# A change to a kernel

A Trainium2 kernel in raw Bass. Each change is traced through the code before it is run; then its result is given, and at the end why.

## The inputs

From the reference program:

~~~python
D_MODEL = 1024
BATCH = 1
SEQ = 256
DEPTH = 2
HEAD_DIM = 64
MOBA_HEADS = 8
MOBA_BLOCK = 256
MOBA_TOPK = 3
MOBA_Q_CHUNK = 32
SSM_D_INNER = D_MODEL
SSM_HEADDIM = 64
SSM_HEADS = SSM_D_INNER // SSM_HEADDIM
SSM_GROUPS = 4
SSM_STATE = 128
SSM_CONV = 4
SSM_CHUNK = 128
DT_MIN = 0.001
DT_MAX = 0.1
A_INIT_MAX = 16.0
DIL_HEADS = D_MODEL // HEAD_DIM
DIL_BRANCHES = ((128, 1), (512, 4), (2048, 16))
DIL_BLOCK = 128
REL_BUCKETS = 32
REL_MAX_DIST = 2048
REL_HEADS = max(MOBA_HEADS, DIL_HEADS)
FFN_DENSE = 2816
N_EXPERTS = 8
MOE_TOPK = 2
FFN_EXPERT = 3584
DEEPNORM_ALPHA = (2.0 * DEPTH) ** 0.25
DEEPNORM_BETA = (8.0 * DEPTH) ** -0.25
LN_EPS = 1e-5
RMS_EPS = 1e-5
N_EVEN = (DEPTH + 1) // 2
N_ODD = DEPTH // 2
MOBA_W = MOBA_HEADS * HEAD_DIM
SSM_BC = SSM_GROUPS * SSM_STATE
SSM_XBC = SSM_D_INNER + 2 * SSM_BC
EVEN_SPLITS = (MOBA_W, 2 * MOBA_W, 3 * MOBA_W, 3 * MOBA_W + SSM_D_INNER, 3 * MOBA_W + SSM_D_INNER + SSM_XBC)
EVEN_MIX = MOBA_W + SSM_D_INNER
~~~

The reference program's inputs, by name, type and shape:

~~~text
x: float32 [1, 256, 1024]
rel_bias: float32 [32, 16]
ln_mix_g: float32 [2, 1024]
ln_mix_b: float32 [2, 1024]
ln_ffn_g: float32 [2, 1024]
ln_ffn_b: float32 [2, 1024]
even_w_in: float32 [1, 1024, 4624]
even_conv_w: float32 [1, 4, 2048]
even_conv_b: float32 [1, 2048]
even_dt_bias: float32 [1, 16]
even_A_log: float32 [1, 16]
even_D: float32 [1, 16]
even_norm_g: float32 [1, 1024]
even_w_out: float32 [1, 1536, 1024]
ffn_w_in: float32 [1, 1024, 5632]
ffn_w_down: float32 [1, 2816, 1024]
odd_w_qkv: float32 [1, 1024, 3072]
odd_w_out: float32 [1, 1024, 1024]
moe_router: float32 [1, 1024, 8]
moe_w_in: float32 [1, 8, 1024, 7168]
moe_w_down: float32 [1, 8, 3584, 1024]
~~~

## The kernel

This version passes the check below. Parts that the changes do not touch are left out, as marked.

~~~python
import math
from contextlib import ExitStack, contextmanager
import numpy as np
import concourse.bass as bass
from concourse import mybir
F32 = mybir.dt.float32
F32R = mybir.dt.float32r
BF16 = mybir.dt.bfloat16
ALU = mybir.AluOpType
ACT = mybir.ActivationFunctionType
AX_X = mybir.AxisListType.X
P = 128
SEQ = 256
D = 1024
TT = SEQ // P
KC = D // P
HD = 64
EH = 8
OH = 16
SH = 16
# ... lines 21 to 24 left out
NE = 8
FE = 3584
BUCKETS = 32
# ... lines 28 to 31 left out
RAW = 6
# ... lines 33 to 38 left out
C_W = 784
def shape_constants():
# ... lines 41 to 50 left out
    hot = np.zeros((BUCKETS + 1, 2, 512), np.float32)
# ... lines 52 to 60 left out
        hot[BUCKETS, 1, col] = math.log(seen) / QSCALE if seen else MASKED
    return c, hot
class Tally:
# ... lines 64 to 66 left out
    def at(self, back=0):
        v = self.n - back
        for i, k in self.loops:
            v = i * k + v
        return v
# ... lines 72 to 77 left out
def rounds(eng, count, steps):
    first = {t: t.n for t in steps}
# ... lines 80 to 91 left out
def trunk(nc, x, rel_bias, ln_mix_g, ln_mix_b, ln_ffn_g, ln_ffn_b, even_w_in, even_conv_w,
# ... lines 93 to 95 left out
    with ExitStack() as ctx:
        def sb(name, shape, dt=F32):
            return ctx.enter_context(nc.sbuf_tensor(name, shape, dt))
        def sem(name):
            return ctx.enter_context(nc.semaphore(name))
# ... lines 101 to 103 left out
        t_hi = sb("t_hi", [P, 12 * SEQ], F32R)
        t_lo = sb("t_lo", [P, 12 * SEQ], F32R)
        aT_hi = sb("aT_hi", [P, 512], F32R)
        aT_lo = sb("aT_lo", [P, 512], F32R)
        xn = sb("xn", [P, TT, D])
        con = sb("con", [P, C_W])
        zt = sb("zt", [P, 512], BF16)
        arena = sb("arena", [P, 17200])
        rel33 = sb("rel33", [BUCKETS + 1, OH])
        pcol = sb("pcol", [P, 80])
        w_dt = sb("w_dt", [P, KC, SH])
        hpar = sb("hpar", [P, 3, SH])
        dts = sb("dts", [P, 8, TT * SH])
        acs = sb("acs", [P, TT, SH])
# ... lines 118 to 125 left out
        rout = sb("rout", [P, KC, NE])
# ... lines 127 to 134 left out
        ident = con[:, C_ID:C_ID + P]
        upper = con[:, C_UP:C_UP + P]
        upper_ones = con[:, C_UP:C_UP + 2 * P]
        ones = con[:, C_ONE:C_ONE + P]
# ... lines 139 to 149 left out
        hot = arena[0:BUCKETS + 1, 12336:12336 + 1024].rearrange("p (l s) -> p l s", l=2)
        crow = arena[0:80, 16432:16560]
        tbs = arena[0:OH, 13360:14384].rearrange("p (l s) -> p l s", l=2)
# ... lines 153 to 161 left out
        F_o = area(0, OH * SEQ).rearrange("p (h s) -> p h s", h=OH)
        qz_o = area(4096, OH * SEQ).rearrange("p (h s) -> p h s", h=OH)
# ... lines 164 to 166 left out
        mix_o = area(4096, TT * D).rearrange("p (t c) -> p t c", t=TT)
        a_sb = area(14336, 512)
        s_sb = area(14848, 512)
        acc = area(0, TT * D).rearrange("p (t c) -> p t c", t=TT)
        Pm = area(2048, TT * P).rearrange("p (t j) -> p t j", t=TT)
# ... lines 172 to 177 stand in the diff
        mT_lo = t_lo[:, :].rearrange("p (c s) -> p c s", c=12)
        xg_hi = t_hi[:, 0:D].rearrange("p (c j) -> p c j", c=KC)
        xg_lo = t_lo[:, 0:D].rearrange("p (c j) -> p c j", c=KC)
        ps = ctx.enter_context(nc.psum_tensor("ps", [P, 8, 512], F32))
        table = nc.dram_tensor("bias_by_distance", [2, OH, 512], F32, kind="Internal").ap()
        raw_in = [sem(f"raw_in{i}") for i in range(RAW)]
        hi_done = sem("hi_done")
# ... lines 185 to 190 stand in the diff
        tab_sb = sem("tab_sb")
        tab_out = sem("tab_out")
        F_in = sem("F_in")
        tr_ps = sem("tr_ps")
        tr_hi = sem("tr_hi")
        tr_lo = sem("tr_lo")
        proj_ps = sem("proj_ps")
# ... lines 198 to 203 stand in the diff
        acs_ps = sem("acs_ps")
        acs_sb = sem("acs_sb")
        s_ps = sem("s_ps")
        neg_max = sem("neg_max")
        p_sb = sem("p_sb")
# ... lines 209 to 248 left out
        sc_add = sem("sc_add")
        zeroed = sem("zeroed")
        done = sem("done")
# ... lines 252 to 266 left out
        def _(sp):
            unit = Tally()
            def load(src, chunks):
                slot = unit.n % RAW
                if unit.started(RAW - 1) and (unit.loops or unit.n >= RAW):
                    sp.wait_ge(lo_done, unit.at(RAW - 1))
# ... lines 273 to 278 stand in the diff
                    load(w_in[:, 4 * half:4 * half + 4, c0:c0 + 512], 4)
            w_o = even_w_out[0].rearrange("(k p) n -> p k n", p=P)
            for u in range(6):
                load(w_o[:, 2 * u:2 * u + 2, :], 2)
            f_in = ffn_w_in[0].rearrange("(k p) n -> p k n", p=P)
            f_dn = ffn_w_down[0].rearrange("(k p) n -> p k n", p=P)
            def ffn_in(c):
                load(f_in[:, :, bass.ds(c, 256)], KC)
                load(f_in[:, :, bass.ds(c + FFN, 256)], KC)
            ffn_in(0)
            with rounds(sp, (FFN_STEPS - 1) // 2, {unit: 6}) as i:
# ... lines 290 to 310 left out
            def all_experts():
                with rounds(sp, NE, {unit: 42}) as e:
                    up_block(e, 0)
                    up_block(e, FE)
                    with rounds(sp, FE_STEPS - 1, {unit: 6}) as f:
# ... lines 316 to 320 left out
            sp.wait_ge(rt_dve, 4)
            with sp.If(sp.value_load(runs[0:1, 0:1], min_val=NE, max_val=NE * ROUNDS) > NE):
                all_experts()
            sp.wait_ge(x_new, 4 * TT)
            sp.dma_start(out[0].rearrange("(t p) c -> p t c", p=P), xn[:, :, :]).then_inc(done, 16)
            sp.wait_ge(done, 16)
        @block.gpsimd
# ... lines 328 to 335 stand in the diff
            pool.dma_start(hot, hot_in[:, :, :]).then_inc(con_in, 16)
            pool.dma_start(crow[0:64, :], even_conv_w[0].rearrange("k (c p) -> (k c) p", p=P)).then_inc(con_in, 16)
            pool.dma_start(crow[64:80, :], even_conv_b[0].rearrange("(c p) -> c p", p=P)).then_inc(con_in, 16)
            pool.dma_start(w_dt[:, :, :], even_w_in[0].rearrange("(k p) n -> p k n", p=P)[:, :, 4608:4624]).then_inc(con_in, 16)
            for n, src in enumerate((even_dt_bias, even_A_log, even_D)):
                pool.dma_start(hpar[:, n, :], everywhere(src[0], SH)).then_inc(con_in, 16)
            pool.memset(qz_e, 0.0).then_inc(set_up, 1)
            pool.memset(xp, 0.0).then_inc(set_up, 1)
            pool.memset(zt[:, :], 0.0).then_inc(set_up, 1)
            pool.wait_ge(tab_sb, 2)
            pool.dma_start(table.rearrange("l h s -> h l s"), tbs).then_inc(tab_out, 16)
            pool.wait_ge(tab_out, 16)
            pool.dma_start(F_e, bass.AP(table.tensor, table.offset, [[1, P], [512, EH], [1, SEQ]])).then_inc(F_in, 16)
            pool.wait_ge(att_sb, 2)
            pool.dma_start(normg, everywhere(even_norm_g[0], D)).then_inc(par_in, 16)
            pool.wait_ge(mix_sb, 1)
            pool.dma_start(F_o, bass.AP(table.tensor, table.offset + OH * 512, [[1, P], [512, OH], [1, SEQ]])).then_inc(F_in, 16)
            pool.memset(qz_o, 0.0).then_inc(set_up, 1)
# ... lines 354 to 356 left out
            pool.dma_start(rout[:, :, :], moe_router[0].rearrange("(k p) e -> p k e", p=P)).then_inc(con_in, 16)
# ... lines 358 to 362 left out
        def _(act):
            unit = Tally()
            def hi():
                n = unit.n
                turn = 16 * (n // RAW + 1)
                for i, k in unit.loops:
                    turn = i * (16 * k // RAW) + turn
                act.wait_ge(raw_in[n % RAW], turn)
                if unit.loops or n >= CUT:
                    act.wait_ge(w_used, unit.at(CUT - 1))
# ... lines 373 to 379 left out
            def project_evac(n):
# ... lines 381 to 383 left out
                for b in range(2):
                    src = ps[:, 2 * (n % 2) + b, :]
                    if kind == "z":
                        act.activation(zs[:, b, c0 - 1536:c0 - 1024], src, ACT.Silu).then_inc(proj_sb, 1)
                    elif kind == "v":
                        at = c0 - (1024 if even else 2048)
                        act.activation((v_e if even else v_o)[:, b, at:at + 512], src, ACT.Copy).then_inc(proj_sb, 1)
                    elif kind == "k":
                        at = (c0 - (512 if even else 1024)) // P + 2 * b
                        act.activation((kT_e if even else kT_o)[:, at:at + 2, :], src.rearrange("p (c s) -> p c s", c=2), ACT.Copy).then_inc(proj_sb, 1)
                    elif kind == "x":
                        at = (c0 - 2560) // P + 2 * b
                        act.activation(xp[:, at:at + 2, CONV - 1:], src.rearrange("p (c s) -> p c s", c=2), ACT.Copy).then_inc(proj_sb, 1)
                    else:
                        if b == 0:
                            act.wait_ge(set_up, 4 if even else 5)
                        h0 = 2 * (c0 // P + 2 * b)
                        q = qz_e if even else qz_o
                        for s in range(2):
                            rows = slice(HD * s, HD * s + HD)
                            act.activation(q[rows, h0 + s:h0 + s + 3:2, :], src[rows, :].rearrange("p (c s) -> p c s", c=2), ACT.Copy).then_inc(proj_sb, 1)
# ... lines 405 to 408 left out
            def attention(heads, work, first):
                p = work[:, 0:1024].rearrange("p (b s) -> p b s", b=2)
                for g, (t, hs) in enumerate(groups(heads)):
                    act.wait_ge(neg_max, first + g + 1)
                    if g >= 2:
                        act.wait_ge(pT_ps, first + g - 1)
                    w = 512 // len(hs)
                    for m, h in enumerate(hs):
                        act.activation(p[:, g % 2, m * w:(m + 1) * w], ps[:, g % 2, m * w:(m + 1) * w], ACT.Exp,
# ... lines 418 to 423 left out
            for n, (kind, _) in enumerate(EVEN):
                hi()
                hi()
                if n >= 1:
# ... lines 428 to 443 stand in the diff
            for b in range(4):
                act.wait_ge(xs_ps, b + 1)
                act.activation(xs[:, b // 2, 512 * (b % 2):512 * (b % 2) + 512], ps[:, b, :], ACT.Copy).then_inc(xs_sb, 1)
            for h in range(SH):
# ... lines 448 to 450 left out
                act.activation(decay[:, h % 2, :], tmpd[:, h % 2, :], ACT.Exp).then_inc(dec_sb, 1)
            act.wait_ge(dt_dve, 5)
            act.activation(gss[:, 1, :], gss[:, 0, :], ACT.Sqrt).then_inc(dt_act, 1)
# ... lines 454 to 460 left out
            def ffn_silu():
                act.wait_ge(h_ps, h_c.up())
                if a_c.started():
                    act.wait_ge(a_dve, a_c.at())
                a_c.up()
                act.activation(s_sb, ps[:, 4, :], ACT.Silu).then_inc(s_act, 1)
            def ffn_hi(first=False):
                act.wait_ge(a_dve, a_c.at())
                if not first:
                    act.wait_ge(w_used, unit.at(1))
                act.activation(aT_hi[:, :], a_sb, ACT.Copy).then_inc(aT_h, 1)
            def turned():
                act.wait_ge(aT_ps, t_c.up())
                act.activation(aT_hi[:, :], ps[:, 2, :], ACT.Copy).then_inc(aT_h, 1)
# ... lines 475 to 504 left out
            act.activation(l1[:, 5, :], l1[:, 4, :], ACT.Exp).then_inc(rt_act, 1)
# ... lines 506 to 514 left out
            def silu():
                act.wait_ge(h_ps, h_c.up())
                act.wait_ge(a_dve, a_c.at())
# ... lines 518 to 545 left out
        def _(dve):
# ... lines 547 to 549 left out
            def mine(ins):
                ins.then_inc(own_sem[0], 1)
                own.up()
            def settle():
                dve.wait_ge(own_sem[0], own.at())
# ... lines 555 to 566 left out
            def conv(j):
# ... lines 568 to 570 left out
                for k in range(1, CONV):
                    settle()
                    for c in range(4 * j, 4 * j + 4):
                        ins = dve.scalar_tensor_tensor(out=cv[:, c, :], in0=xp[:, c, k:k + SEQ], scalar=pcol[:, 16 * k + c:16 * k + c + 1],
                                                       in1=cv[:, c, :], op0=ALU.mult, op1=ALU.add)
                        if k == CONV - 1 and c == 4 * j + 3:
                            ins.then_inc(conv_raw, 1)
                        else:
                            mine(ins)
            def attention(heads, work, first, banks):
                pT = work[:, 1024:2048].rearrange("p (b s) -> p b s", b=2)
                gs = groups(heads)
                def maxima(g):
                    t, hs = gs[g]
                    dve.wait_ge(s_ps, first + g + 1)
# ... lines 586 to 589 left out
                    dve.tensor_scalar(rneg[:, g % 2, 0:len(hs)], rmx[:, g % 2, 0:len(hs)], -QSCALE, None, ALU.mult).then_inc(neg_max, 1)
                def turned(g):
                    dve.wait_ge(pT_ps, first + g + 1)
                    if g >= 2:
                        dve.wait_ge(pv_ps, first + g - 1)
# ... lines 595 to 608 left out
                dve.wait_ge(pv_ps, first + len(gs))
                mix = mix_e if heads == EH else mix_o
                for t in range(TT):
                    for half in range(heads // 8):
                        dve.tensor_tensor(mix[:, t, 512 * half:512 * half + 512].rearrange("p (h c) -> p h c", h=8),
                                          ps[:, banks + t * (heads // 8) + half, :].rearrange("p (h c) -> p h c", h=8),
                                          rinv[:, t, 8 * half:8 * half + 8].rearrange("p (h o) -> p h o", o=1).to_broadcast([P, 8, HD]),
                                          ALU.mult).then_inc(att_sb, 1)
            def layer_norm(n, parts):
# ... lines 618 to 620 left out
                for t in range(TT):
                    for half in range(2):
                        cols = slice(512 * half, 512 * half + 512)
                        mine(dve.scalar_tensor_tensor(out=xn[:, t, cols], in0=xn[:, t, cols], scalar=ALPHA, in1=parts(t, half),
                                                      op0=ALU.mult, op1=ALU.add))
                settle()
                for t in range(TT):
                    for half in range(2):
                        mine(dve.bn_stats(stat[:, t, half, :], xn[:, t, 512 * half:512 * half + 512]))
# ... lines 630 to 633 left out
                dve.tensor_scalar(rstd[:, :, 0], mv[:, :, 1], EPS, None, ALU.add).then_inc(ln_var, 1)
                dve.wait_ge(ln_sd, n + 1)
                mine(dve.reciprocal(rstd[:, :, 2], rstd[:, :, 1]))
                settle()
                for t in range(TT):
                    mine(dve.tensor_scalar(xn[:, t, :], xn[:, t, :], mv[:, t, 0:1], rstd[:, t, 2:3], ALU.subtract, ALU.mult))
                settle()
                dve.wait_ge(par_in, 16 * (3 + 2 * n))
                for t in range(TT):
                    mine(dve.tensor_tensor(xn[:, t, :], xn[:, t, :], gb[:, 0, :], ALU.mult))
                settle()
# ... lines 645 to 702 stand in the diff
            for t in range(TT):
                dve.wait_ge(xs_sb, 2 * t + 2)
                dve.tensor_tensor(xdt[:, t, :].rearrange("p (h c) -> p h c", h=SH), xs[:, t, :].rearrange("p (h c) -> p h c", h=SH),
                                  per_head(dts[:, 0, SH * t:SH * t + SH]), ALU.mult).then_inc(xdt_sb, 1)
            dve.wait_ge(xdt_sb, 2)
            for t in range(TT):
                mine(dve.tensor_tensor(xs[:, t, :].rearrange("p (h c) -> p h c", h=SH), xs[:, t, :].rearrange("p (h c) -> p h c", h=SH),
                                       per_head(hpar[:, 2, :]), ALU.mult))
            def differences(h):
# ... lines 712 to 715 left out
                dve.tensor_scalar(tmpd[:, h % 2, 0:256], ps[:, b, 0:256], acs[:, 0, h:h + 1], 0.0, ALU.subtract, ALU.min).then_inc(seg_sb, 1)
                dve.tensor_scalar(tmpd[:, h % 2, 256:384], ps[:, b, 128:256], acs[:, 1, h:h + 1], 0.0, ALU.subtract, ALU.min).then_inc(seg_sb, 1)
            def masked_cb(g):
# ... lines 719 to 722 left out
                dve.tensor_tensor(cbm[:, g % 2, 0:128], ps[:, b, 0:128], upper, ALU.mult).then_inc(cb_sb, 1)
                dve.tensor_copy(cbm[:, g % 2, 128:256], ps[:, b, 128:256]).then_inc(cb_sb, 1)
                dve.tensor_tensor(cbm[:, g % 2, 256:384], ps[:, b, 256:384], upper, ALU.mult).then_inc(cb_sb, 1)
            differences(0)
            for h in range(SH):
                if h % 4 == 0:
                    masked_cb(h // 4)
                if h + 1 < SH:
# ... lines 731 to 733 left out
                dve.tensor_tensor(decay[:, h % 2, :], decay[:, h % 2, :], cbm[:, (h // 4) % 2, :], ALU.mult).then_inc(m_sb, 1)
            dve.wait_ge(y_ps, SH)
            settle()
            for t in range(TT):
                for half in range(2):
                    cols = slice(512 + 512 * half, 1024 + 512 * half)
                    mine(dve.tensor_tensor(mix_e[:, t, cols], ps[:, 2 * t + half, :], xs[:, t, 512 * half:512 * half + 512], ALU.add))
            settle()
            for t in range(TT):
                mine(dve.tensor_tensor(mix_e[:, t, 512:1536], mix_e[:, t, 512:1536], zs[:, t, :], ALU.mult))
            settle()
            gw = D // SG
            for t in range(TT):
                mine(dve.tensor_tensor(xs[:, t, :], mix_e[:, t, 512:1536], mix_e[:, t, 512:1536], ALU.mult))
            settle()
            mine(dve.tensor_reduce(gss[:, 2, :], xs.rearrange("p t (g c) -> p (t g) c", g=SG), AX_X, ALU.add))
            settle()
            dve.tensor_scalar(gss[:, 0, :], gss[:, 2, :], 1.0 / gw, EPS, ALU.mult, ALU.add).then_inc(dt_dve, 2)
            dve.wait_ge(dt_act, 4)
            mine(dve.reciprocal(gss[:, 2, :], gss[:, 1, :]))
            settle()
            for t in range(TT):
                y = mix_e[:, t, 512:1536].rearrange("p (g c) -> p g c", g=SG)
                mine(dve.tensor_tensor(y, y, gss[:, 2, SG * t:SG * t + SG].rearrange("p (g o) -> p g o", o=1).to_broadcast([P, SG, gw]), ALU.mult))
            settle()
            dve.wait_ge(par_in, 16)
            mine(dve.tensor_tensor(mix_e[:, 0, 512:1536], mix_e[:, 0, 512:1536], normg, ALU.mult))
            mine(dve.tensor_tensor(mix_e[:, 1, 512:1536], mix_e[:, 1, 512:1536], normg, ALU.mult))
            settle()
            dve.tensor_copy(rtm[:, 0, :], rneg[:, 0, :]).then_inc(mix_sb, 1)
            transposed_lo(1)
            for _ in range(3):
                lo()
            dve.wait_ge(wout_ps, 1)
# ... lines 768 to 773 stand in the diff
                dve.wait_ge(h_ps, h_c.up())
                dve.tensor_tensor(a_sb, s_sb, ps[:, 5, :], ALU.mult).then_inc(a_dve, 1)
            def act_lo(src):
                dve.wait_ge(aT_h, t_c.up())
                dve.tensor_tensor(aT_lo[:, :], src, aT_hi[:, :].bitcast(F32), ALU.subtract).then_inc(aT_l, 1)
# ... lines 779 to 797 left out
            attention(OH, work_o, len(groups(EH)), 4)
# ... lines 799 to 829 left out
            dve.tensor_tensor(l1[:, 4, :], l1[:, 1, :], l1[:, 0, :], ALU.subtract).then_inc(rt_dve, 1)
# ... lines 831 to 854 left out
            dve.tensor_scalar(runs[:, :], l1[0:1, 0, 1:2], float(NE), None, ALU.add).then_inc(rt_dve, 1)
            dve.wait_ge(rt_dve, 4)
            def select():
                for t in range(TT):
                    dve.tensor_scalar(Pm[:, t, :], jrow, rot[:, 0, t:t + 1], None, ALU.is_equal).then_inc(pm_sb, 1)
# ... lines 860 to 866 left out
            ga_c, y_c, sc_c, mt_c, sa_c = Tally(), Tally(), Tally(), Tally(), Tally()
            def gathered():
                for b in range(2):
                    dve.wait_ge(xg_h, ga_c.up())
                    dve.tensor_tensor(xg_lo[:, 4 * b:4 * b + 4, :].rearrange("p c j -> p (c j)"), ps[:, 6 + b, :],
                                      xg_hi[:, 4 * b:4 * b + 4, :].rearrange("p c j -> p (c j)").bitcast(F32), ALU.subtract).then_inc(xg_l, 1)
            def out_parts():
                dve.wait_ge(yh, y_c.up(2))
                for b in range(2):
                    dve.scalar_tensor_tensor(out=y_lo[:, 512 * b:512 * b + 512], in0=ps[:, 4 + b, :], scalar=cj[:, 0:1],
                                             in1=y_hi[:, 512 * b:512 * b + 512].bitcast(F32), op0=ALU.mult, op1=ALU.subtract).then_inc(yl, 1)
            def add_back():
                for t in range(TT):
                    for half in range(2):
                        dve.wait_ge(sc_ps, sc_c.up())
                        a = acc[:, t, 512 * half:512 * half + 512]
                        dve.tensor_tensor(a, a, ps[:, SC_BANKS[2 * t + half], :], ALU.add).then_inc(sc_add, 1)
            def gate():
                dve.wait_ge(s_act, s_c.up())
                dve.wait_ge(h_ps, h_c.up(2))
                dve.tensor_tensor(a_sb, s_sb, ps[:, 1, :], ALU.mult).then_inc(a_dve, 1)
# ... lines 888 to 893 left out
            n_runs = dve.value_load(runs[0:1, 0:1], min_val=NE, max_val=NE * ROUNDS)
            with rounds(dve, n_runs, {unit: 42, s_c: FE_STEPS, h_c: 2 * FE_STEPS, t_c: FE_STEPS, ga_c: 2, y_c: 2, sc_c: 4, mt_c: 1, own: 4}):
                lo()
                lo()
# ... lines 898 to 907 stand in the diff
                dve.tensor_copy(cj[:, :], ps[:, 3, SEQ:SEQ + 1]).then_inc(pmT_sb, 1)
                turn_round()
                select()
                with rounds(dve, FE_STEPS - 1, {unit: 6, s_c: 1, h_c: 2, t_c: 1}):
# ... lines 912 to 922 left out
            add_back()
            dve.wait_ge(sc_add, n_runs * 4 + 4)
            layer_norm(3, lambda t, half: acc[:, t, 512 * half:512 * half + 512])
        @block.tensor
        def _(pe):
            unit = Tally()
            def arrive():
                slot = unit.n % CUT
                unit.up()
                pe.wait_ge(lo_done, unit.at())
                return slot
            def mm(o, a, b, start=False):
                return pe.matmul(o, a, b, start=start, stop=True, skip_group_check=True)
            def mm3(o, a_hi, a_lo, b_hi, b_lo, start=False):
                mm(o, a_hi, b_hi, start)
                mm(o, a_hi, b_lo)
                return mm(o, a_lo, b_hi)
            def turn_parts(n, src):
                for j, b in enumerate(TR_BANKS[n]):
                    if j >= 4:
                        pe.wait_ge(tr_lo, TR_BEFORE[n] + j - 3)
                    for c in range(2):
                        for t in range(TT):
                            col = (2 * j + c) * P
                            ins = pe.transpose(ps[:, b, c * SEQ + t * P:c * SEQ + t * P + P], src[:, t, col:col + P], ident)
                    ins.then_inc(tr_ps, 1)
            def project(n):
# ... lines 950 to 953 left out
                for half in range(2):
                    slot = arrive()
                    w = [a[:, slot, :].rearrange("p (k n) -> p k n", k=4) for a in (w_hi, w_lo)]
                    for j in range(4 if kind in TRANSPOSED else 2):
                        for k in range(4):
                            kc = 4 * half + k
                            if kind in TRANSPOSED:
                                o = ps[:, b0 + j // 2, (j % 2) * SEQ:(j % 2) * SEQ + SEQ]
                                cols = slice(j * P, j * P + P)
                                ins = mm3(o, w[0][:, k, cols], w[1][:, k, cols], xT_hi[:, kc, :], xT_lo[:, kc, :],
                                          start=(kc == 0 and j % 2 == 0))
                            else:
                                toks = slice(j * P, j * P + P)
                                ins = mm3(ps[:, b0 + j, :], xT_hi[:, kc, toks], xT_lo[:, kc, toks], w[0][:, k, :], w[1][:, k, :], start=(kc == 0))
                    ins.then_inc(w_used, 1)
                mm(ps[:, b0, 0:2], zt[:, 0:P], zt[:, 0:2]).then_inc(proj_ps, 1)
            def attention(heads, first, work, banks):
# ... lines 971 to 981 left out
                def logits(g):
# ... lines 983 to 988 left out
                    for m, h in enumerate(hs):
                        ins = mm(o[:, m * w:(m + 1) * w], q[:, h, t * P:t * P + P], k[:, h // 2, 0:w])
                    ins.then_inc(s_ps, 1)
                def turn(g):
                    pe.wait_ge(p_sb, exps[g])
                    if g >= 2:
                        pe.wait_ge(pT_sb, first + g - 1)
                    for j in range(4):
                        ins = pe.transpose(ps[:, 2 + g % 2, j * P:j * P + P], p[:, g % 2, j * P:j * P + P], ident)
                    ins.then_inc(pT_ps, 1)
                def values(g):
                    t, hs = gs[g]
                    pe.wait_ge(pT_sb, first + g + 1)
                    for m, h in enumerate(hs):
                        b = banks + t * (heads // 8) + h // 8
                        for kc in range(t + 1):
                            j = m * (t + 1) + kc
                            ins = mm(ps[:, b, (h % 8) * HD:(h % 8) * HD + HD], pT[:, g % 2, j * P:j * P + P],
                                     v[:, kc, h * HD:h * HD + HD], start=(h % 8 == 0 and kc == 0))
                    ins.then_inc(pv_ps, 1)
                logits(0)
                for g in range(len(gs)):
                    if g + 1 < len(gs):
                        logits(g + 1)
                    turn(g)
# ... lines 1014 to 1016 left out
            def project_out(n, chunks, banks):
                for _ in range(chunks // 2):
                    slot = arrive()
                    w = [a[:, slot, :].rearrange("p (k n) -> p k n", k=2) for a in (w_hi, w_lo)]
                    for k in range(2):
                        kc = project_out.kc
                        project_out.kc += 1
                        for t in range(TT):
                            for half in range(2):
                                cols = slice(512 * half, 512 * half + 512)
                                toks = slice(t * P, t * P + P)
                                ins = mm3(ps[:, banks + 2 * t + half, :], mT_hi[:, kc, toks], mT_lo[:, kc, toks], w[0][:, k, cols], w[1][:, k, cols],
# ... lines 1029 to 1054 stand in the diff
            pe.wait_ge(conv_act, 4)
            pe.wait_ge(pT_sb, len(groups(EH)))
            for b in range(4):
                for c in range(4):
                    ins = pe.transpose(ps[:, b, c * P:c * P + P], cv[:, 4 * (b % 2) + c, (b // 2) * P:(b // 2) * P + P], ident)
                ins.then_inc(xs_ps, 1)
            pe.wait_ge(acs_sb, 1)
            pe.wait_ge(att_sb, 2)
            def sums(h):
# ... lines 1064 to 1066 left out
                mm(ps[:, b, 0:256], dts[:, 1, h:h + 1].to_broadcast([P, P]), upper_ones, start=True)
                mm(ps[:, b, 128:256], dts[:, 1, SH + h:SH + h + 1].to_broadcast([P, P]), upper).then_inc(seg_ps, 1)
            def group_cb(g):
# ... lines 1070 to 1072 left out
                mm(ps[:, 6 + g % 2, 0:256], B[:, 0:P], C, start=True)
                mm(ps[:, 6 + g % 2, 256:384], B[:, P:SEQ], C[:, P:SEQ]).then_inc(cb_ps, 1)
# ... lines 1075 to 1077 left out
            for h in range(SH):
# ... lines 1079 to 1089 left out
                mm(ps[:, 2 + h // 8, col:col + HD], M[:, 2 * P:3 * P], xh[1]).then_inc(y_ps, 1)
# ... lines 1091 to 1103 left out
            def ffn_up():
                if a_c.started():
                    pe.wait_ge(a_dve, a_c.at())
                a_c.up()
                for bank in (4, 5):
                    slot = arrive()
                    w = [a[:, slot, :].rearrange("p (k n) -> p k n", k=KC) for a in (w_hi, w_lo)]
                    for j in range(2):
                        cols = slice(j * P, j * P + P)
                        for kc in range(KC):
                            ins = mm3(ps[:, bank, j * SEQ:j * SEQ + SEQ], w[0][:, kc, cols], w[1][:, kc, cols], xT_hi[:, kc, :], xT_lo[:, kc, :],
                                      start=(j == 0 and kc == 0))
                    ins.then_inc(w_used, 1)
                mm(ps[:, 4, 0:2], zt[:, 0:P], zt[:, 0:2]).then_inc(h_ps, 1)
            def ffn_down():
# ... lines 1119 to 1121 left out
                for k in range(2):
                    for t in range(TT):
                        toks = slice(k * SEQ + t * P, k * SEQ + t * P + P)
                        for half in range(2):
                            cols = slice(512 * half, 512 * half + 512)
                            ins = mm3(ps[:, 2 * t + half, :], aT_hi[:, toks], aT_lo[:, toks], w[0][:, k, cols], w[1][:, k, cols])
                ins.then_inc(w_used, 1)
# ... lines 1129 to 1134 left out
            mm(ps[:, 0, 0:2], zt[:, 0:P], zt[:, 0:2]).then_inc(wout_ps, 1)
            pe.wait_ge(x_new, 2 * TT)
            turn_parts(3, xn)
# ... lines 1138 to 1142 left out
            attention(OH, len(groups(EH)), work_o, 4)
            pe.wait_ge(att_sb, 2 + 4)
            turn_parts(4, mix_o)
            pe.wait_ge(tr_lo, TR_BEFORE[5])
            project_out.kc = 0
            project_out(2, 8, 4)
# ... lines 1149 to 1160 stand in the diff
            mm(ps[:, 5, NE:2 * NE], ones, lg[:, 7, 0:NE])
            mm(ps[:, 5, NE:2 * NE], strict, lg[:, 7, NE:2 * NE])
            mm(ps[:, 5, 2 * NE:3 * NE], ones, lg[:, 7, 0:NE])
            mm(ps[:, 5, 2 * NE:3 * NE], ones, lg[:, 7, NE:2 * NE]).then_inc(rt_ps, 1)
            pm_c, xg_c, y_c, pt_c, sa_c, se_c = Tally(), Tally(), Tally(), Tally(), Tally(), Tally()
            def gather():
                pe.wait_ge(pm_sb, pm_c.up(2))
                for b in range(2):
                    for c in range(4):
                        kc = 4 * b + c
                        for t in range(TT):
                            ins = mm(ps[:, 6 + b, c * P:c * P + P], xn[:, t, kc * P:kc * P + P], Pm[:, t, :], start=(t == 0))
                    ins.then_inc(ga_ps, 1)
            def up(bank):
                for half in range(2):
                    slot = arrive()
                    w = [a[:, slot, :].rearrange("p (k n) -> p k n", k=4) for a in (w_hi, w_lo)]
                    for k in range(4):
                        kc = 4 * half + k
                        ins = mm3(ps[:, bank, :], xg_hi[:, kc, :], xg_lo[:, kc, :], w[0][:, k, :], w[1][:, k, :], start=(kc == 0))
                    ins.then_inc(w_used, 1)
                mm(ps[:, bank, 0:2], zt[:, 0:P], zt[:, 0:2]).then_inc(h_ps, 1)
            def turn():
                pe.wait_ge(a_dve, a_c.at())
                for c in range(4):
                    ins = pe.transpose(ps[:, 2, c * P:c * P + P], a_sb[:, c * P:c * P + P], ident)
                ins.then_inc(aT_ps, 1)
            def down():
                pe.wait_ge(aT_l, t_c.up())
                for u in range(2):
                    slot = arrive()
                    w = [a[:, slot, :].rearrange("p (k n) -> p k n", k=2) for a in (w_hi, w_lo)]
                    for k in range(2):
                        rows = slice((2 * u + k) * P, (2 * u + k) * P + P)
                        for half in range(2):
                            cols = slice(512 * half, 512 * half + 512)
                            ins = mm3(ps[:, 4 + half, :], aT_hi[:, rows], aT_lo[:, rows], w[0][:, k, cols], w[1][:, k, cols])
                    ins.then_inc(w_used, 1)
            def scatter():
                pe.wait_ge(yl, y_c.up(2))
# ... lines 1201 to 1216 stand in the diff
            mm(ps[:, 5, :], zt[:, 0:P], zt[:, :], start=True).then_inc(down_ps, 1)
            gather()
# ... lines 1219 to 1235 stand in the diff
                    turn()
                pe.wait_ge(pmT_sb, pt_c.up(2))
                gather()
# ... lines 1239 to 1245 stand in the diff
_OUTS = [((1, SEQ, D), "float32")]
def kernel(**inputs):
    import numpy as _np
    import concourse.bacc as _bacc
    from concourse import mybir as _mybir
# ... lines 1251 to 1254 left out
    named += list(zip(("const", "hot"), shape_constants()))
# ... lines 1256 to 1263 left out
~~~

## The check

Each version is built for the chip and then run in the instruction-level simulator with its race detector on. The run must end, and the outputs must be finite and agree with the reference within bounds. A version can fail by a data race, a semaphore race, a deadlock, NaN or inf, wrong values, a read of memory that it has not written, or a refusal by the build. The simulator fills memory that was never written with NaN and refuses most reads of bytes that still belong to an earlier tile.

## Change 1, to the kernel above

~~~diff
--- before.py
+++ after.py
@@ -172,6 +172,8 @@
         y_hi = t_hi[:, 1024:2048]
         y_lo = t_lo[:, 1024:2048]
         PmT = t_hi[:, 2048:2048 + SEQ]
+        r_hi = t_hi[:, 2304:2304 + KC * NE]
+        r_lo = t_lo[:, 2304:2304 + KC * NE]
         xT_hi = t_hi[:, 0:KC * SEQ].rearrange("p (c s) -> p c s", c=KC)
         xT_lo = t_lo[:, 0:KC * SEQ].rearrange("p (c s) -> p c s", c=KC)
         mT_hi = t_hi[:, :].rearrange("p (c s) -> p c s", c=12)
@@ -185,6 +187,7 @@
         lo_done = sem("lo_done")
         w_used = sem("w_used")
         con_in = sem("con_in")
+        x_in = sem("x_in")
         par_in = sem("par_in")
         set_up = sem("set_up")
         tab_ps = sem("tab_ps")
@@ -198,6 +201,8 @@
         proj_sb = sem("proj_sb")
         conv_raw = sem("conv_raw")
         conv_act = sem("conv_act")
+        wdt_cut = sem("wdt_cut")
+        rout_cut = sem("rout_cut")
         dt_ps = sem("dt_ps")
         dt_dve = sem("dt_dve")
         dt_act = sem("dt_act")
@@ -273,6 +278,8 @@
                 dst = raw[:, slot, :].rearrange("p (k n) -> p k n", k=chunks)
                 sp.dma_start(dst, src).then_inc(raw_in[slot], 16)
                 unit.up()
+            sp.dma_start(con[:, :], const_in[:, :]).then_inc(x_in, 16)
+            sp.dma_start(xn[:, :, :], x[0].rearrange("(t p) c -> p t c", p=P)).then_inc(x_in, 16)
             w_in = even_w_in[0].rearrange("(k p) n -> p k n", p=P)
             for _, c0 in EVEN:
                 for half in range(2):
@@ -328,8 +335,6 @@
         def _(pool):
             def everywhere(src, n):
                 return bass.AP(src.tensor, src.offset, [[0, P], [1, n]])
-            pool.dma_start(con[:, :], const_in[:, :]).then_inc(con_in, 16)
-            pool.dma_start(xn[:, :, :], x[0].rearrange("(t p) c -> p t c", p=P)).then_inc(con_in, 16)
             pool.memset(rel33[:, :], 1.0).then_inc(set_up, 1)
             pool.wait_ge(set_up, 1)
             pool.dma_start(rel33[0:BUCKETS, :], rel_bias[:, :]).then_inc(con_in, 16)
@@ -428,16 +433,18 @@
                     if n == 6:
                         act.wait_ge(set_up, 4)
                     project_evac(n - 1)
+                if n == 3:
+                    act.wait_ge(dt_dve, 1)
+                    act.activation(dts[:, 2, :], dts[:, 1, :], ACT.Exp).then_inc(dt_act, 1)
+                    act.activation(hpar[:, 1, :], hpar[:, 1, :], ACT.Exp).then_inc(dt_act, 1)
+                if n == 4:
+                    act.wait_ge(dt_dve, 2)
+                    act.activation(dts[:, 4, :], dts[:, 3, :], ACT.Ln).then_inc(dt_act, 1)
                 if n >= 8:
                     silu_conv(n - 8)
             project_evac(len(EVEN) - 1)
             for j in range(1, 4):
                 silu_conv(j)
-            act.wait_ge(dt_dve, 1)
-            act.activation(dts[:, 2, :], dts[:, 1, :], ACT.Exp).then_inc(dt_act, 1)
-            act.activation(hpar[:, 1, :], hpar[:, 1, :], ACT.Exp).then_inc(dt_act, 1)
-            act.wait_ge(dt_dve, 2)
-            act.activation(dts[:, 4, :], dts[:, 3, :], ACT.Ln).then_inc(dt_act, 1)
             attention(EH, work_e, 0)
             for _ in range(CUT):
                 hi()
@@ -645,58 +652,74 @@
                 for t in range(TT):
                     dve.tensor_tensor(xn[:, t, :], xn[:, t, :], gb[:, 1, :], ALU.add).then_inc(x_new, 1)
             EXPS_EVEN = sum(len(hs) for _, hs in groups(EH))
-            dve.wait_ge(tab_ps, 1)
-            dve.tensor_copy(tbs, ps[0:OH, 0:2, :]).then_inc(tab_sb, 1)
-            dve.tensor_copy(pcol[:, :], ps[:, 2, 0:80]).then_inc(tab_sb, 1)
+            def softplus_a():
+                dve.wait_ge(dt_ps, 1)
+                mine(dve.tensor_tensor(dts[:, 0, :].rearrange("p (t h) -> p t h", t=TT), ps[:, 4, 0:TT * SH].rearrange("p (t h) -> p t h", t=TT),
+                                       hpar[:, 0:1, :].to_broadcast([P, TT, SH]), ALU.add))
+                settle()
+                mine(dve.tensor_scalar(dts[:, 1, :], dts[:, 0, :], -1.0, None, ALU.mult))
+                settle()
+                dve.tensor_tensor(dts[:, 1, :], dts[:, 0, :], dts[:, 1, :], ALU.min).then_inc(dt_dve, 1)
+            def softplus_b():
+                dve.wait_ge(dt_act, 2)
+                dve.tensor_scalar(dts[:, 3, :], dts[:, 2, :], 1.0, None, ALU.add).then_inc(dt_dve, 1)
+            def softplus_c():
+                dve.wait_ge(dt_dve, 2)
+                mine(dve.tensor_scalar(dts[:, 5, :], dts[:, 3, :], 1.0, None, ALU.subtract))
+                settle()
+                mine(dve.tensor_scalar(dts[:, 6, :], dts[:, 5, :], 0.0, None, ALU.is_equal))
+                mine(dve.tensor_scalar(dts[:, 5, :], dts[:, 5, :], 1e-30, None, ALU.max))
+                settle()
+                mine(dve.reciprocal(dts[:, 7, :], dts[:, 5, :]))
+                mine(dve.tensor_tensor(dts[:, 6, :], dts[:, 6, :], dts[:, 2, :], ALU.mult))
+                settle()
+                mine(dve.tensor_tensor(dts[:, 7, :], dts[:, 7, :], dts[:, 2, :], ALU.mult))
+                settle()
+                dve.wait_ge(dt_act, 3)
+                mine(dve.tensor_tensor(dts[:, 7, :], dts[:, 7, :], dts[:, 4, :], ALU.mult))
+                settle()
+                mine(dve.tensor_tensor(dts[:, 7, :], dts[:, 7, :], dts[:, 6, :], ALU.add))
+                settle()
+                mine(dve.tensor_scalar(dts[:, 0, :], dts[:, 0, :], 0.0, None, ALU.max))
+                settle()
+                mine(dve.tensor_tensor(dts[:, 0, :], dts[:, 0, :], dts[:, 7, :], ALU.add))
+                settle()
+                mine(dve.tensor_tensor(dts[:, 1, :].rearrange("p (t h) -> p t h", t=TT), dts[:, 0, :].rearrange("p (t h) -> p t h", t=TT),
+                                       hpar[:, 1:2, :].to_broadcast([P, TT, SH]), ALU.mult))
+                settle()
+                dve.tensor_scalar(dts[:, 1, :], dts[:, 1, :], -1.0, None, ALU.mult).then_inc(dt_dve, 1)
+            def small_parts(src, at_hi, at_lo, done):
+                dve.tensor_copy(at_hi, src).then_inc(done, 1)
+                dve.wait_ge(done, 1)
+                dve.tensor_tensor(at_lo, src, at_hi.bitcast(F32), ALU.subtract).then_inc(done, 1)
             transposed_lo(0)
             for n in range(len(EVEN)):
                 lo()
                 lo()
+                if n == 0:
+                    dve.wait_ge(con_in, 128)
+                    small_parts(w_dt[:, :, :].rearrange("p k h -> p (k h)"), aT_hi[:, 0:KC * SH], aT_lo[:, 0:KC * SH], wdt_cut)
+                if n == 2:
+                    dve.wait_ge(tab_ps, 1)
+                    dve.tensor_copy(tbs, ps[0:OH, 6:8, :]).then_inc(tab_sb, 1)
+                    dve.tensor_copy(pcol[:, :], ps[:, 5, 0:80]).then_inc(tab_sb, 1)
+                if n == 3:
+                    softplus_a()
+                if n == 4:
+                    softplus_b()
+                if n == 5:
+                    softplus_c()
                 if n >= 7:
                     if n == 7:
                         dve.wait_ge(tab_sb, 2)
+                        dve.wait_ge(acs_ps, 1)
+                        dve.tensor_copy(acs[:, :, :].rearrange("p t h -> p (t h)"), ps[:, 5, 0:TT * SH]).then_inc(acs_sb, 1)
                     conv(n - 7)
             conv(2)
             conv(3)
-            dve.wait_ge(dt_ps, 1)
-            dve.wait_ge(con_in, 160)
-            mine(dve.tensor_tensor(dts[:, 0, :].rearrange("p (t h) -> p t h", t=TT), ps[:, 4, 0:TT * SH].rearrange("p (t h) -> p t h", t=TT),
-                                   hpar[:, 0:1, :].to_broadcast([P, TT, SH]), ALU.add))
-            settle()
-            mine(dve.tensor_scalar(dts[:, 1, :], dts[:, 0, :], -1.0, None, ALU.mult))
-            settle()
-            dve.tensor_tensor(dts[:, 1, :], dts[:, 0, :], dts[:, 1, :], ALU.min).then_inc(dt_dve, 1)
-            dve.wait_ge(dt_act, 2)
-            dve.tensor_scalar(dts[:, 3, :], dts[:, 2, :], 1.0, None, ALU.add).then_inc(dt_dve, 1)
-            dve.wait_ge(dt_dve, 2)
-            mine(dve.tensor_scalar(dts[:, 5, :], dts[:, 3, :], 1.0, None, ALU.subtract))
-            settle()
-            mine(dve.tensor_scalar(dts[:, 6, :], dts[:, 5, :], 0.0, None, ALU.is_equal))
-            mine(dve.tensor_scalar(dts[:, 5, :], dts[:, 5, :], 1e-30, None, ALU.max))
-            settle()
-            mine(dve.reciprocal(dts[:, 7, :], dts[:, 5, :]))
-            mine(dve.tensor_tensor(dts[:, 6, :], dts[:, 6, :], dts[:, 2, :], ALU.mult))
-            settle()
-            mine(dve.tensor_tensor(dts[:, 7, :], dts[:, 7, :], dts[:, 2, :], ALU.mult))
-            settle()
-            dve.wait_ge(dt_act, 3)
-            mine(dve.tensor_tensor(dts[:, 7, :], dts[:, 7, :], dts[:, 4, :], ALU.mult))
-            settle()
-            mine(dve.tensor_tensor(dts[:, 7, :], dts[:, 7, :], dts[:, 6, :], ALU.add))
-            settle()
-            mine(dve.tensor_scalar(dts[:, 0, :], dts[:, 0, :], 0.0, None, ALU.max))
-            settle()
-            mine(dve.tensor_tensor(dts[:, 0, :], dts[:, 0, :], dts[:, 7, :], ALU.add))
-            settle()
-            mine(dve.tensor_tensor(dts[:, 1, :].rearrange("p (t h) -> p t h", t=TT), dts[:, 0, :].rearrange("p (t h) -> p t h", t=TT),
-                                   hpar[:, 1:2, :].to_broadcast([P, TT, SH]), ALU.mult))
-            settle()
-            dve.tensor_scalar(dts[:, 1, :], dts[:, 1, :], -1.0, None, ALU.mult).then_inc(dt_dve, 1)
             attention(EH, work_e, 0, 6)
             for _ in range(CUT):
                 lo()
-            dve.wait_ge(acs_ps, 1)
-            dve.tensor_copy(acs[:, :, :].rearrange("p t h -> p (t h)"), ps[:, 5, 0:TT * SH]).then_inc(acs_sb, 1)
             dve.wait_ge(acs_sb, 1)
             def per_head(a):
                 return a.rearrange("p (h o) -> p h o", o=1).to_broadcast([P, SH, HD])
@@ -768,6 +791,8 @@
             layer_norm(0, lambda t, half: ps[:, OUT_BANKS[0] + 2 * t + half, :])
             lo()
             transposed_lo(2)
+            dve.wait_ge(con_in, 144)
+            small_parts(rout[:, :, :].rearrange("p k e -> p (k e)"), r_hi, r_lo, rout_cut)
             h_c, s_c, t_c = Tally(), Tally(), Tally()
             def ffn_gate():
                 dve.wait_ge(s_act, s_c.up())
@@ -898,10 +923,10 @@
                 out_parts()
                 lo()
                 lo()
+                add_back()
                 lo()
                 gate()
                 lo()
-                add_back()
                 act_lo(ps[:, 2, :])
                 dve.wait_ge(pmT_ps, mt_c.up())
                 dve.tensor_copy(PmT, ps[:, 3, 0:SEQ]).then_inc(pmT_sb, 1)
@@ -1029,26 +1054,36 @@
                                           start=(kc == 0))
                     ins.then_inc(w_used, 1)
                 mm(ps[:, banks, 0:2], zt[:, 0:P], zt[:, 0:2]).then_inc(wout_ps, 1)
-            pe.wait_ge(con_in, 160)
-            for l in range(2):
-                mm(ps[0:OH, l, :], rel33[:, :], hot[:, l, :], start=True)
-            pe.transpose(ps[:, 2, 0:80], crow, ident[0:80, 0:80]).then_inc(tab_ps, 1)
+            def tables():
+                pe.wait_ge(con_in, 128)
+                pe.wait_ge(set_up, 1)
+                for l in range(2):
+                    mm(ps[0:OH, 6 + l, :], rel33[:, :], hot[:, l, :], start=True)
+                pe.transpose(ps[:, 5, 0:80], crow, ident[0:80, 0:80]).then_inc(tab_ps, 1)
+                pe.wait_ge(wdt_cut, 2)
+                w = [a[:, 0:KC * SH].rearrange("p (k h) -> p k h", k=KC) for a in (aT_hi, aT_lo)]
+                for t in range(TT):
+                    for kc in range(KC):
+                        toks = slice(t * P, t * P + P)
+                        ins = mm3(ps[:, 4, t * SH:t * SH + SH], xT_hi[:, kc, toks], xT_lo[:, kc, toks], w[0][:, kc, :], w[1][:, kc, :],
+                                  start=(t == 0 and kc == 0))
+                ins.then_inc(dt_ps, 1)
+            def running_sums():
+                pe.wait_ge(dt_dve, 3)
+                mm(ps[:, 5, 0:SH], upper, dts[:, 1, 0:SH], start=True)
+                mm(ps[:, 5, SH:2 * SH], ones, dts[:, 1, 0:SH])
+                mm(ps[:, 5, SH:2 * SH], upper, dts[:, 1, SH:2 * SH]).then_inc(acs_ps, 1)
+            pe.wait_ge(x_in, 32)
             turn_parts(0, xn)
-            pe.wait_ge(tab_sb, 2)
-            pe.wait_ge(set_up, 4)
             pe.wait_ge(tr_lo, TR_BEFORE[1])
             for n in range(len(EVEN)):
                 project(n)
-            for t in range(TT):
-                for kc in range(KC):
-                    for part in (xT_hi, xT_lo):
-                        ins = mm(ps[:, 4, t * SH:t * SH + SH], part[:, kc, t * P:t * P + P].bitcast(F32), w_dt[:, kc, :],
-                                 start=(t == 0 and kc == 0 and part is xT_hi))
-            ins.then_inc(dt_ps, 1)
-            pe.wait_ge(dt_dve, 3)
-            mm(ps[:, 5, 0:SH], upper, dts[:, 1, 0:SH], start=True)
-            mm(ps[:, 5, SH:2 * SH], ones, dts[:, 1, 0:SH])
-            mm(ps[:, 5, SH:2 * SH], upper, dts[:, 1, SH:2 * SH]).then_inc(acs_ps, 1)
+                if n == 1:
+                    tables()
+                if n == 6:
+                    running_sums()
+            pe.wait_ge(tab_sb, 2)
+            pe.wait_ge(set_up, 4)
             pe.wait_ge(proj_sb, pieces_by[len(EVEN) - 1])
             pe.wait_ge(F_in, 16)
             attention(EH, 0, work_e, 6)
@@ -1149,12 +1184,13 @@
             pe.wait_ge(x_new, 3 * TT)
             turn_parts(5, xn)
             pe.wait_ge(tr_lo, TR_BEFORE[6])
-            pe.wait_ge(con_in, 176)
+            pe.wait_ge(rout_cut, 2)
             for t in range(TT):
                 for kc in range(KC):
-                    for part in (xT_hi, xT_lo):
-                        ins = mm(ps[:, 4, t * NE:t * NE + NE], part[:, kc, t * P:t * P + P].bitcast(F32), rout[:, kc, :],
-                                 start=(t == 0 and kc == 0 and part is xT_hi))
+                    toks = slice(t * P, t * P + P)
+                    cols = slice(kc * NE, kc * NE + NE)
+                    ins = mm3(ps[:, 4, t * NE:t * NE + NE], xT_hi[:, kc, toks], xT_lo[:, kc, toks], r_hi[:, cols], r_lo[:, cols],
+                              start=(t == 0 and kc == 0))
             ins.then_inc(rt_ps, 1)
             pe.wait_ge(rt_dve, 2)
             mm(ps[:, 5, 0:NE], strict, lg[:, 7, 0:NE], start=True)
@@ -1201,16 +1237,18 @@
                 for t in range(TT):
                     for half in range(2):
                         n = 2 * t + half
-                        if n == 3:
-                            pe.wait_ge(sc_add, sa_c.at() + 1)
                         cols = slice(512 * half, 512 * half + 512)
                         mm(ps[:, SC_BANKS[n], :], PmT[:, t * P:t * P + P], y_hi[:, cols], start=True)
                         mm(ps[:, SC_BANKS[n], :], PmT[:, t * P:t * P + P], y_lo[:, cols]).then_inc(sc_ps, 1)
                 sa_c.up(4)
-            def gate_up():
+            def gate_up(first=False):
                 pe.wait_ge(a_dve, a_c.at())
                 a_c.up()
                 up(0)
+                if first:
+                    scatter()
+                    for b in range(2):
+                        mm(ps[:, 4 + b, :], zt[:, 0:P], zt[:, :], start=True)
                 up(1)
             pe.wait_ge(rt_dve, 4)
             mm(ps[:, 4, :], zt[:, 0:P], zt[:, :], start=True)
@@ -1219,17 +1257,14 @@
             n_runs = pe.value_load(runs[0:1, 0:1], min_val=NE, max_val=NE * ROUNDS)
             with rounds(pe, n_runs, {unit: 42, pm_c: 2, xg_c: 2, y_c: 2, sa_c: 4, t_c: FE_STEPS, a_c: FE_STEPS, pt_c: 2}):
                 pe.wait_ge(xg_l, xg_c.up(2))
-                gate_up()
-                scatter()
-                for b in range(2):
-                    mm(ps[:, 4 + b, :], zt[:, 0:P], zt[:, :], start=True)
-                turn()
+                gate_up(first=True)
                 pe.wait_ge(sc_add, sa_c.at())
                 for t in range(TT):
                     pe.transpose(ps[:, 3, t * P:t * P + P], Pm[:, t, :], ident)
                 for t in range(TT):
                     ins = mm(ps[:, 3, SEQ:SEQ + 1], Pm[:, t, :], rot[:, 0, 2 + t:3 + t], start=(t == 0))
                 ins.then_inc(pmT_ps, 1)
+                turn()
                 with rounds(pe, FE_STEPS - 1, {unit: 6, t_c: 1, a_c: 1}):
                     gate_up()
                     down()
@@ -1239,7 +1274,7 @@
                 down()
                 mm(ps[:, 4, 0:2], zt[:, 0:P], zt[:, 0:2]).then_inc(down_ps, 1)
             scatter()
-SC_BANKS = [6, 7, 3, 6]
+SC_BANKS = [6, 7, 3, 2]
 _INS = ["x", "rel_bias", "ln_mix_g", "ln_mix_b", "ln_ffn_g", "ln_ffn_b", "even_w_in", "even_conv_w",
         "even_conv_b", "even_dt_bias", "even_A_log", "even_D", "even_norm_g", "even_w_out",
         "ffn_w_in", "ffn_w_down", "odd_w_qkv", "odd_w_out", "moe_router", "moe_w_in", "moe_w_down"]
~~~

### Trace

1. Hunks in order.
 - `r_hi`/`r_lo`: new views of `t_hi`/`t_lo`, columns 2304 to 2367.
 - `x_in`, `wdt_cut`, `rout_cut`: new semaphores.
 - SP now loads `con` and `xn` on `x_in`. Pool loses both loads, so `con_in` counts fall by 32.
 - ACT: Exp, Exp and Ln of dt move into the loop at n=3 and n=4.
 - DVE: softplus is split over n=3, 4 and 5. `small_parts` runs at n=0, the table copies at n=2 (banks 6, 7, 5) and the `acs` copy at n=7.
 - DVE: `small_parts` of `rout` follows `transposed_lo(2)`. In the expert loop `add_back()` moves up, ahead of the third `lo()` after `out_parts()`.
 - PE: `tables()` after project(1), `running_sums()` after project(6). The waits on `tab_sb` 2 and `set_up` 4 move from before the project loop to after it.
 - PE router: `mm3` on the cut router. `scatter` loses a wait, `gate_up(first=True)` contains the scatter, and `turn()` moves after the Pm transposes. `SC_BANKS[3]` goes from 6 to 2.

2. `con_in` counts. Pool's increments are rel33 16, hot 32, two crow loads 64, w_dt 80 and three hpar loads 128. Both waits for 128 therefore need all eight. Could the `rout` load help meet 128 early? It is issued after Pool's `wait_ge(tab_sb, 2)`. DVE reaches `tab_sb` only after its own wait for 128 at n=0 and after `tab_ps`, which follows PE's wait. So it cannot, and 144 is exact for `rout`.

3. `x_in`. Two loads give 32, and PE waits 32 before `turn_parts(0, xn)`, so `ident` and `xn` are present there. Full 32 means both loads have landed. Later users of `con` come after PE.

4. dt chain. PE `tables()` waits `wdt_cut` 2, which DVE gives at n=0 after units 0 and 1. Project(1) needs units 2 and 3 (DVE n=1), so there is no cycle. DVE n=2 waits `tab_ps`, and n=3 waits `dt_ps`, both from `tables()`. ACT n=3 waits `dt_dve` 1 after its hi for units 6 and 7, which DVE n=3 needs first. DVE n=4 waits `dt_act` 2. ACT gives that after project_evac(2), and project(2) needs units 4 and 5, already cut. ACT n=4 waits `dt_dve` 2 from DVE n=4, and DVE n=5 waits `dt_act` 3. PE waits `dt_dve` 3 after project(6), and DVE n=7 waits `acs_ps`. All these progress. `hpar` is covered by DVE's wait for 128, carried to ACT by `dt_dve`.

5. Banks 4 to 7 in the loop. project uses banks 0 to 3 (`2 * (n % 2)`). tables uses 6, 7, 5 and 4. `running_sums` restarts bank 5 after `dt_dve` 3, which DVE raises at n=5, after its `pcol` copy at n=2. The `acs` copy reads bank 5 after `acs_ps`. Banks 6 and 7 are reused by attention after `wait_ge(tab_sb, 2)`. The assignments in `TR_BANKS` are left out. `pe.wait_ge(tr_lo, TR_BEFORE[1])` stands before the loop.

6. The moved `set_up` wait. Pool's increments are rel33 1, qz_e 2, xp 3, zt 4: `pool.memset(zt[:, :], 0.0).then_inc(set_up, 1)`. Who reads zt before PE's new `wait_ge(set_up, 4)`? Every project(n) ends with `mm(ps[:, b0, 0:2], zt[:, 0:P], zt[:, 0:2]).then_inc(proj_ps, 1)`. Before the change the wait for 4 stood ahead of `project(0)`. Now project(0) runs with only `x_in` 32, `tr_lo` and `lo_done` behind it.

 Does any of these imply zt? `x_in` comes from SP's loads. `tr_lo` comes from DVE after ACT and PE. `lo_done` 1 and 2 come from DVE's first two `lo()` calls, whose inputs are SP loads through ACT. DVE's own wait on `con_in` comes after those two calls, and Pool's DMAs are issued before the zt memset anyway, so they say nothing about it.

 ACT's printed `set_up` waits are at n=6 and in the q evacuation, both after the `proj_ps` of project(0), so they cannot order its read. `tables()` waits only `set_up` 1, after project(1).

 Lines 950 to 953 of project are left out. The old program needed no `set_up` wait there, and they are unchanged. On the printed lines, the zt write on Pool and its read on PE are unordered.

7. What that looks like in a run. Pool issues eight DMAs, then two larger memsets, then zt. PE must first get `x` and two weight units, cut both, and run 96 matmuls in project(0). So zt is probably written in time and holds zeros. The values may come out right, but nothing orders the accesses. The Trainium skill's overview page says engines run in parallel and synchronize only through semaphores, and calls unsynced access to the same memory a real hazard. The finding is a race on `zt`, in project(0) and again in project(1).

8. Expert round, order. DVE cuts units 1 and 2, and PE runs up(0). `scatter()` waits `yl`, given by `out_parts()`. DVE then cuts units 3 and 4 and waits `sc_ps` in `add_back()`, while PE's scatter does not need units 3 and 4. Then up(1) runs and `gate()` gets its second `h_ps`. There is no cycle in the printed lines; ACT's round is left out.

9. Scatter banks 6, 7, 3, 2 are now distinct. Banks 6 and 7 were gathered into xg, and `pe.wait_ge(xg_l, xg_c.up(2))` comes first. Bank 3's PmT and `cj` copies were awaited through `pmT_sb`. Bank 2's transposes were read before `aT_l`, which down() awaited. `turn()` rewrites bank 2 only after `pe.wait_ge(sc_add, sa_c.at())`. The dropped wait for n == 3 belonged to the reuse of bank 6, so it goes rightly.

10. Clearing banks 4 and 5 in `gate_up` follows scatter's `yl` wait, so `out_parts` has read them. This closes.

11. Router. `small_parts` writes `r_hi` and signals 1, DVE waits for it, then `r_lo` signals 2, which PE awaits. xT occupies columns 0 to 2047 and PmT 2048 to 2303, so columns 2304 to 2367 are clear of both. mT uses all 3072 columns. Its even reader is finished before `layer_norm(0)`, but `transposed_lo(4)` of the odd block writes 12 chunks or fewer: mix_o has 8 chunks, columns 0 to 2047, so r survives. `aT_hi` columns 0 to 127 hold the cut `w_dt`, read before `dt_ps`, long before the FFN.

12. Weighing. The arena overlaps with the tables being read later (`hot`, `crow`, `tbs` against the first evacuations) depend on left-out layouts and are not charged. The certain fault on printed lines is the unordered `zt` access in project(0). It comes early, and the race detector should report it even if the memset happens to finish first. Uninitialised reads would need Pool to lag and rank lower. The forecast is a data race.

Verdict before the run: it fails with a data race (chance of passing: 12 in 100).

### Result

The version failed with a data race.

~~~text
RaceCondition: Single-core race (core 0)
READ(zt) without proper synchronization with prior op WRITE(zt) which is Pool instruction #16, but this READ is only synchronized with Pool instructions through #4.
Prior Instruction I-516 :  PL Memset out=[dt.bfloat16@zt_set:[[512, 128], [1, 512]]] mode=Const constant=0  update:S[set_up]++1
Current Instruction I-2240 :  PE Matmult out=[dt.float32@ps_set:[[4096, 128], [1, 2]]] in=[dt.bfloat16@zt_set:[[512, 128], [1, 2]], dt.bfloat16@zt_set:[[512, 128], [1, 128]]] start_tensor_calc=False stop_tensor_calc=True tile_size=(128, 128) tile_position=(0, 0)  update:S[proj_ps]++1
  Fil
~~~

## Trying a fix

Step 6 found it: the message's WRITE(zt), Pool instruction #16 (I-516), is the fourth `set_up` increment, and I-2240, which increments `proj_ps`, is the closing matmul of `project`. Its read is synchronized only through Pool #4. The wait for 4 must precede `project(0)`.

~~~diff
--- before.py
+++ after.py
@@ -1076,4 +1076,5 @@
             pe.wait_ge(x_in, 32)
             turn_parts(0, xn)
+            pe.wait_ge(set_up, 4)
             pe.wait_ge(tr_lo, TR_BEFORE[1])
             for n in range(len(EVEN)):
@@ -1084,5 +1085,4 @@
                     running_sums()
             pe.wait_ge(tab_sb, 2)
-            pe.wait_ge(set_up, 4)
             pe.wait_ge(proj_sb, pieces_by[len(EVEN) - 1])
             pe.wait_ge(F_in, 16)
~~~

The moved wait orders every PE read of `zt` after its memset. Pool reaches its fourth increment waiting only for its own first, so no cycle arises. The fifth increment follows `mix_sb`, well after this wait. `tables()` and its wait for `con_in` 128 stay after `project(1)`. The remaining risk is a hidden race: early evacuations may overlap `hot` or `crow` in the arena, whose layout is partly left out. Chance of passing: 87 in 100.

The patched version passed the check.

The run confirms that the moved wait clears the race and that nothing else in the change trips the check; the patched version was not run on a chip. The patch cures the fault. It also makes `turn_parts(0, xn)` the last PE work that may run before the `qz_e` and `xp` memsets finish, so the overlap of `project(0)` with them is given up. A wait directly before the `zt` matmul in `project` would leave more of it.

## Why change 1 failed

The deciding rule is the one on the overview page of the Trainium skill: the engines run in parallel and synchronize only through semaphores, so unsynced access to the same memory is a real hazard. Before the change, `pe.wait_ge(set_up, 4)` stood ahead of the project loop and ordered the zeroing of `zt` before every use of it. A chip is exposed too: if Pool lags, products of stale `zt` add into two columns of the projection. It was not run there.

The trace in hindsight. Step 6 decided it, and its count of Pool's increments holds. Recounted: eight loads give 128 and `rout` 144; `r_hi` ends at column 2367; xT ends at 2047. Step 7's "96 matmuls" and "two larger memsets" rest on left-out lines: `EVEN`, `TRANSPOSED`, and the shapes of `qz_e` and `xp`; a first kind outside `TRANSPOSED` would give 48. Its list of `project(0)` and `project(1)` may be short: `tables()` waits only for 1, and whether ACT's wait for 4 in the q evacuation reaches `project(2)` rests on left-out lines. The pass in the simulator leaves the changes of steps 8 to 11 standing in the patched version, though no run tested them alone; it settles nothing about the chip.

To carry over. When a wait on a shared counting semaphore is moved later, list each increment in its producer's order and check that every read or write the old wait covered is still ordered, including reads of tiny helper operands such as a zero tile, before its new place.
